# Adaptive-norm transformer block: delta-rule and stick-breaking attention, gated feed-forward

A Trainium2 kernel in Tile, and a series of changes to it. Each change is traced through the code, then its result is given.

`run_jobs` streams each weight matrix through `raw` tiles, splits every tile into `wh` and `wl` on Activation and DVE, and accumulates three matmuls per slice and output block in two `acc` banks of a job. After each k slice it calls `pump`, which emits some steps of the oldest generator in `chains`: first four `gdn_chain`, then four `sb_chain`. Large tiles share the six `s16` slots of pool `big`; chain temporaries share the `h2` slots, and a tile takes its slot at its first write. Tile derives the waits for data from the tracked accesses, and `order()` additionally keeps PE in program order from the end of the outer steps to `unorder()`. A second `run_jobs` applies the gates, the projections and the feed-forward part.

## The inputs

The reference program's inputs, by name, type and shape:

~~~text
x: float32 [1, 256, 2048]
c: float32 [1, 2048]
w_mod: float32 [1, 2048, 12288]
b_mod: float32 [1, 12288]
norm1_w: float32 [1, 2048]
w_in: float32 [1, 2048, 18464]
q_norm_w: float32 [1, 128]
k_norm_w: float32 [1, 128]
conv_w: float32 [1, 4, 6144]
a_log: float32 [1, 16]
dt_bias: float32 [1, 16]
o_norm_w: float32 [1, 128]
p_a: float32 [1, 2048, 2048]
p_b: float32 [1, 2048, 2048]
w_out: float32 [1, 2048, 2048]
norm2_w: float32 [1, 2048]
w_gate: float32 [1, 2048, 5632]
w_up: float32 [1, 2048, 5632]
w_down: float32 [1, 5632, 2048]
~~~

## The kernel

This version passes the check below. Parts that the changes do not touch are left out, as marked.

~~~python
from collections import deque
from contextlib import ExitStack
import numpy as np
import concourse.bass as bass
import concourse.tile as tile
from concourse import mybir
F32 = mybir.dt.float32
F32R = mybir.dt.float32r
AF = mybir.ActivationFunctionType
ALU = mybir.AluOpType
AX = mybir.AxisListType
PSUM = bass.MemoryType.PSUM
P = 128
D = 2048
T = 256
NB = T // P
KT = D // P
H = 16
HG = 4
NG = H // HG
DFF = 5632
EPS = 1e-6
RAWS = 6
PUMP_G2 = 1.4
PUMP_GL = 1.1
PUMP_S = 1.0
PUMP_GA = 1.6
BGF = 120
AHEAD = 2
H2 = 5
F_G = 1
F_BV = 1
ORD = 1
ORD2 = 0
LEVELS = (2, 4, 8, 16, 32)
ISD = float(128 ** -0.5)
OFF_SBQ, OFF_SBK, OFF_SBV = 0, 2048, 4096
OFF_GQ, OFF_GK, OFF_GV = 6144, 8192, 10240
OFF_Z, OFF_BA, OFF_GA, OFF_GB = 12288, 14336, 14368, 16416
def shape_constants():
    r = np.arange(P)[:, None]
    c = np.arange(P)[None, :]
    q = np.arange(64)[None, :]
    cols = [
        (r == c),
        np.ones((P, P)),
        (r <= c),
        (r > c),
# ... lines 49 to 53 left out
    cols += [((r // s) == 2 * (q // s)) for s in LEVELS]
    return np.ascontiguousarray(np.concatenate([np.asarray(m, np.float32) for m in cols], axis=1))
class Job:
    def __init__(self, w, c0, act, done, kt=KT, chan=False, pump=2, hooks=None, before=None, tag="acc", kb=0):
        self.w, self.c0, self.act, self.done = w, c0, act, done
        self.kt, self.chan, self.pump = kt, chan, pump
        self.hooks = hooks or {}
        self.before = before
        self.tag, self.kb = tag, kb
def body(tc, cst, x, c, w_mod, b_mod, norm1_w, w_in, q_norm_w, k_norm_w, conv_w, a_log, dt_bias,
         o_norm_w, p_a, p_b, w_out, norm2_w, w_gate, w_up, w_down, out, dbg=None):
    nc = tc.nc
    ctx = ExitStack()
    x, w_mod, b_mod, w_in, p_a, p_b, w_out, w_gate, w_up, w_down, out, conv_w = (
        t[0] for t in (x, w_mod, b_mod, w_in, p_a, p_b, w_out, w_gate, w_up, w_down, out, conv_w))
    xv = x.rearrange("(b p) d -> p b d", p=P)
    cp = ctx.enter_context(tc.tile_pool(name="cp", bufs=1))
    wp = ctx.enter_context(tc.tile_pool(name="wp", bufs=1))
    big = ctx.enter_context(tc.tile_pool(name="big", bufs=6))
    ps = ctx.enter_context(tc.tile_pool(name="ps", bufs=4, space=PSUM))
    def bank(name, tag="ms"):
        return ps.tile([P, 512], F32, tag=tag, name=name)
    def s16(name, dt=F32):
        return big.tile([P, 16, T], dt, tag="s16", name=name)
    def mm(o, lhsT, rhs, start=True, stop=True):
        nc.tensor.matmul(o, lhsT=lhsT, rhs=rhs, start=start, stop=stop, skip_group_check=True)
    def tt(o, a, b, op):
        nc.vector.tensor_tensor(out=o, in0=a, in1=b, op=op)
    def stt(o, a, s, b, op0, op1, **kw):
        nc.vector.scalar_tensor_tensor(out=o, in0=a, scalar=s, in1=b, op0=op0, op1=op1, **kw)
    def act(o, i, f, **kw):
        nc.scalar.activation(out=o, in_=i, func=f, **kw)
    def f32(t):
        return t.bitcast(F32)
    cs = cp.tile([P, 8 * P + 64 * len(LEVELS)], F32, name="cs")
    nc.sync.dma_start(out=cs, in_=cst)
    ident, ones, triU, triL, negtriL, negones, maskS, m1 = (cs[:, i * P:(i + 1) * P] for i in range(8))
    xmask = [cs[:, 8 * P + 64 * i:8 * P + 64 * (i + 1)] for i in range(len(LEVELS))]
    rmask = cp.tile([P, 4, P], F32R, name="rmask")
    for i, m in enumerate((triU, negtriL, negones, ones)):
        nc.scalar.copy(out=rmask[:, i], in_=m)
    triUr, negtriLr, negonesr, onesr = (rmask[:, i] for i in range(4))
    xm = [m.bitcast(mybir.dt.uint32) for m in xmask]
    def tr(o, i):
        nc.tensor.transpose(o, i, ident)
    rows = cp.tile([P, P], F32, name="rows")
    crow = cp.tile([96, 2, P], F32, name="crow")
# ... lines 101 to 106 left out
    nc.sync.dma_start(out=rows[50:51], in_=o_norm_w)
    act(rows[32:48], rows[32:48], AF.Silu)
    cols = cp.tile([P, 64], F32, name="cols")
    pb = bank("pb_cols")
    tr(pb[:, 0:P], rows)
    nc.vector.tensor_copy(out=cols, in_=pb[:, 0:64])
    n1c, n2c, cc = cols[:, 0:16], cols[:, 16:32], cols[:, 32:48]
    onc = cols[:, 50:51]
    qkw = cp.tile([P, 2], F32, name="qkw")
    nc.vector.tensor_scalar(out=qkw[:, 0:1], in0=cols[:, 48:49], scalar1=ISD, scalar2=None, op0=ALU.mult)
    nc.vector.tensor_copy(out=qkw[:, 1:2], in_=cols[:, 49:50])
    half = cp.tile([P, 16], F32, name="half")
    nc.gpsimd.memset(half, -0.5)
    def rsqrt(o, i):
        nc.gpsimd.tensor_tensor(out=o, in0=i, in1=half[:, 0:o.shape[-1]], op=ALU.pow)
    def mod_steps(i, acc, tag, width, bufs):
# ... lines 123 to 127 left out
        def load(n):
            k, j = parts[n]
            t = wp.tile([P, width], F32, tag=tag, name=f"wm{i}_{n}", bufs=bufs)
            nc.sync.dma_start(out=t, in_=w_mod[k * P:(k + 1) * P, v0 + j:v0 + j + width])
            tiles[n] = t
        load(0)
        for n, (k, j) in enumerate(parts):
# ... lines 135 to 137 left out
            stt(acc[:, j:j + width], t, cc[:, k:k + 1], acc[:, j:j + width], ALU.mult, ALU.add)
            yield
    def mod_cols(acc, o):
        for j in range(2):
            b = bank("pb_mod")
            for i in range(8):
                k = 8 * j + i
                mm(b[:, i * 64:(i + 1) * 64], acc[:, k * P:(k + 1) * P], ones[:, 0:64])
            nc.vector.tensor_copy(out=o[:, 8 * j:8 * j + 8], in_=b[:, 0:512:64])
            yield
    def mod_bcast(acc, o, pool):
        for j in range(4):
            sl = slice(j * 512, (j + 1) * 512)
            hi = pool.tile([P, 512], F32R, tag="c2", name="bch", bufs=4)
            lo = pool.tile([P, 512], F32R, tag="c2", name="bcl", bufs=4)
            nc.scalar.copy(out=hi, in_=acc[:, sl])
            tt(lo, acc[:, sl], f32(hi), ALU.subtract)
            yield
            b = bank("pb_bc")
            mm(b, onesr, hi, True, False)
            mm(b, onesr, lo, False, True)
            nc.scalar.copy(out=o[:, sl], in_=b)
            yield
    chains = deque()
    tph = {}
    credit = [0.0]
    def pump(n):
        credit[0] = min(credit[0] + n, 3.0) if n < 100 else n
        n = int(credit[0])
        credit[0] -= n
        while n > 0 and chains:
            try:
                next(chains[0])
                n -= 1
            except StopIteration:
                chains.popleft()
    def drain():
        while chains:
            pump(1000)
    background = deque()
    def pump_bg(n=1):
        while n > 0 and background and "tp" in tph:
            try:
                next(background[0])
                n -= 1
            except StopIteration:
                background.popleft()
    guard = []
    def order():
        if ORD:
            g = tc.manual_schedule(engines={mybir.EngineType.PE})
            g.__enter__()
            guard.append(g)
    def unorder():
        while guard:
            guard.pop().__exit__(None, None, None)
    def run_jobs(jobs, bg_every=0, outer=(), bg_from=0):
        steps = [(j, q) for group in outer for q in range(group[0].kt // 2) for j in group]
        n_outer = len(steps)
        steps += [(j, q) for j in jobs for q in range(j.kt // 2)]
        ns = len(steps)
        raws, splits = {}, {}
        def load(n):
            j, q = steps[n]
            r = wp.tile([P, 2, 512], F32, tag="raw", name="raw", bufs=RAWS)
            nc.sync.dma_start(out=r, in_=j.w[j.kb * P + q * 256:j.kb * P + (q + 1) * 256, j.c0:j.c0 + 512].rearrange("(k p) n -> p k n", p=P))
            raws[n] = r
        def split(n):
            r = raws.pop(n)
            wh = wp.tile([P, 2, 512], F32R, tag="wh", name="wh", bufs=3)
            wl = wp.tile([P, 2, 512], F32R, tag="wl", name="wl", bufs=3)
            nc.scalar.copy(out=wh, in_=r)
            tt(wl, r, f32(wh), ALU.subtract)
            splits[n] = (wh, wl)
        for n in range(min(RAWS - 1, ns)):
            load(n)
        for n in range(AHEAD):
            split(n)
        tick = 0
        for n, (j, q) in enumerate(steps):
            if n + RAWS - 1 < ns:
                load(n + RAWS - 1)
            if n == n_outer and (outer or ORD2):
                order()
            if n + AHEAD < ns:
                split(n + AHEAD)
            if q == 0:
                if j.before:
                    j.before()
                j.acc = [bank("acc", j.tag) for _ in range(2)]
            wh, wl = splits.pop(n)
            acc = j.acc
            for kk in range(2):
                k = q * 2 + kk
                if k in j.hooks:
                    j.hooks[k]()
                ah, al = j.act()
                ka = j.kb + k
                first, last = k == 0, k == j.kt - 1
                if j.chan:
                    for cb in range(4):
                        o = acc[cb // 2][:, (cb % 2) * T:(cb % 2 + 1) * T]
                        s = slice(cb * P, (cb + 1) * P)
                        mm(o, wh[:, kk, s], ah[:, ka], first and cb % 2 == 0, False)
                        mm(o, wh[:, kk, s], al[:, ka], False, False)
                        mm(o, wl[:, kk, s], ah[:, ka], False, last)
                else:
                    for b in range(NB):
                        s = slice(b * P, (b + 1) * P)
                        mm(acc[b], ah[:, ka, s], wh[:, kk], first, False)
                        mm(acc[b], al[:, ka, s], wh[:, kk], False, False)
                        mm(acc[b], ah[:, ka, s], wl[:, kk], False, last)
                if n < n_outer and sums:
                    next(sums[0], None)
                    if tick % 3 == 0:
                        next(sums[0], None)
                pump(j.pump)
                tick += 1
                if bg_every and tick >= bg_from and tick % bg_every == 0:
                    pump_bg()
            if q == j.kt // 2 - 1:
                j.done(acc)
    tps_cm = tc.tile_pool(name="tps", bufs=1, reuse_waits="tile")
    tps = tps_cm.__enter__()
    acc01 = big.tile([P, 2, D], F32, tag="s16", name="acc01")
    accb = big.tile([P, 2, D], F32, tag="s16", name="accb")
# ... lines 264 to 266 left out
    mcols = cp.tile([P, 4, KT], F32, name="mcols")
    pieces = ((0, 4), (4, 4), (8, 4), (12, 2), (14, 2))
    def u_sums(pi):
# ... lines 270 to 272 left out
        for g in range(KT // kg):
            t = tps.tile([P, 2, kg, cn], F32, tag="smod", name="smod", bufs=9)
            for n, v0 in enumerate((D, 0)):
                nc.gpsimd.dma_start(out=t[:, n], in_=w_mod[g * kg * P:(g + 1) * kg * P, v0 + c0:v0 + c0 + cn]
                                    .rearrange("(k p) n -> p k n", p=P))
            for kk in range(kg):
                k = kg * g + kk
                a = (acc01, accb)[k % 2][:, :, c0:c0 + cn]
                if k == 1:
                    nc.vector.tensor_scalar(out=a, in0=t[:, :, kk], scalar1=cc[:, k:k + 1], scalar2=None, op0=ALU.mult)
                else:
                    stt(a, t[:, :, kk], cc[:, k:k + 1], a, ALU.mult, ALU.add)
            yield
        kr = slice(k0, k0 + kn)
        pm = bank("pb_mod")
# ... lines 288 to 293 left out
        nc.vector.tensor_copy(out=mcols[:, 1, kr], in_=pm[:, 256:256 + 64 * kn:64])
        yield
    sums = [u_sums(0)]
    for _ in range(8):
        next(sums[0])
    xs = big.tile([P, NB, D], F32, tag="s16", name="xs")
    nc.sync.dma_start(out=xs, in_=xv)
    wba = tps.tile([P, KT, 32], F32, name="wba")
    nc.sync.dma_start(out=wba, in_=w_in[:, OFF_BA:OFF_BA + 32].rearrange("(k p) n -> p k n", p=P))
    for i in range(2):
        nc.sync.dma_start(out=crow[:, i], in_=conv_w.rearrange("a (k p) -> (a k) p", p=P)[i * 96:(i + 1) * 96])
    adt = cp.tile([P, 2, H], F32, name="adt")
    nc.sync.dma_start(out=adt[:, 0], in_=a_log.partition_broadcast(P))
    nc.sync.dma_start(out=adt[:, 1], in_=dt_bias.partition_broadcast(P))
    cw = cp.tile([P, 2, 96], F32, name="cw")
# ... lines 309 to 313 left out
    ss = cp.tile([P, 4, 8], F32, name="ss")
# ... lines 315 to 318 left out
    rstd1 = cp.tile([P, 2], F32, name="rstd1")
# ... lines 320 to 329 left out
    wbah = tps.tile([P, KT, 32], F32R, name="wbah")
    wbal = tps.tile([P, KT, 32], F32R, name="wbal")
    nc.scalar.copy(out=wbah, in_=wba)
    tt(wbal, wba, f32(wbah), ALU.subtract)
    uh, ul = s16("uh", F32R), s16("ul", F32R)
    uact = lambda: (uh, ul)
    pba = []
    def u_piece(pi):
# ... lines 338 to 340 left out
        if pi + 1 < len(pieces):
            sums.append(u_sums(pi + 1))
        for k in range(k0, k0 + kn, 2):
            for i in range(2):
# ... lines 345 to 348 left out
            tt(ul[:, k2], xT[:, k2], f32(uh[:, k2]), ALU.subtract)
        if not pba:
            pba.append(bank("pb_ba"))
        o = pba[0][0:32, 0:T]
# ... lines 353 to 356 left out
    beta = cp.tile([P, NB, H], F32, name="beta")
    gt = cp.tile([P, NB, H], F32, name="gt")
    gth = cp.tile([P, NB, H], F32R, name="gth")
    gtl = cp.tile([P, NB, H], F32R, name="gtl")
    egc = cp.tile([P, NB, H], F32, name="egc")
    edec = cp.tile([P, H], F32, name="edec")
    def gdn_scalars():
        baT = cp.tile([32, T], F32, name="baT")
# ... lines 365 to 368 left out
        ba = cp.tile([P, NB, 32], F32, name="ba")
        nc.vector.tensor_copy(out=ba, in_=pt[:, 0:64].rearrange("p (b n) -> p b n", b=NB))
        gs = cp.tile([P, 4, NB, H], F32, name="gs")
        ea = cp.tile([P, H], F32, name="ea")
# ... lines 373 to 391 left out
    def bc(v, n=P):
        return v.unsqueeze(2).to_broadcast([P, v.shape[1], n])
    def mid(v, n):
        return v.unsqueeze(1).to_broadcast([P, n, v.shape[1]])
    def four(b):
        return b.rearrange("p (h n) -> p h n", h=4)
    def conv_done(dst, blk, part=None):
        def done(acc):
            if part is not None:
                for i in range(2):
                    tt(part[:, i], acc[i], part[:, i], ALU.add)
                acc = [part[:, i] for i in range(2)]
            for cb in range(4):
                ch = blk * 4 + cb
                src = acc[cb // 2][:, (cb % 2) * T:(cb % 2 + 1) * T]
                d = dst[:, cb]
                w = lambda tap: cwv[:, tap * 48 + ch:tap * 48 + ch + 1]
                act(d, src, AF.Copy, scale=w(3))
                for tap in (2, 1, 0):
                    s = 3 - tap
                    stt(d[:, s:], src[:, :T - s], w(tap), d[:, s:], ALU.mult, ALU.add)
            act(dst, dst, AF.Silu)
        return done
    GDN_ORDER = ("K0 D0 K1 KK0 D1 T0 V0 X0 KK1 Q0 T1 X0 V1 Q0 A0 X0 X1 Q0 Q1 B0 X0 X1 A1 Q0 Q1 B1 X0 X1 . Q0 Q1 . "
                 "Y0 X1 . W0 Q1 . U0 X1 . S0 Q1 . S1 Y1 O0 . W1 R1 . U1 . . O1 . E1").split()
    def gdn_chain(g, qT, kT, vT):
        hs = slice(g * HG, (g + 1) * HG)
        wA, wB = (big.tile([P, 4, 1024], F32, tag="s16", name=f"gw{i}") for i in range(2))
# ... lines 420 to 424 left out
        X = wB[:, 2, 0:512].rearrange("p (s n) -> p s n", n=64)
# ... lines 426 to 428 left out
        rr = tp.tile([P, 2, 16], F32, tag="rr", name="rr", bufs=2)
        r = rr[:, 1]
        rq, rk = r[:, 0:8], r[:, 8:16]
        co = tp.tile([P, 3, 8], F32, tag="co", name="co", bufs=2)
        brk, nbrk2, bge = co[:, 0], co[:, 1], co[:, 2, 0:4]
        sso = tp.tile([P, 4, 8], F32, tag="sso", name="sso", bufs=2)
        flat = lambda t: t.rearrange("p s n -> p (s n)")
        h2 = lambda n, dt=F32: four(tp.tile([P, 512], dt, tag="h2", name=n, bufs=H2))
# ... lines 437 to 440 left out
        def gates(c):
            Gh, Gl = h2("Gh", F32R), h2("Gl", F32R)
            for h in range(HG):
                hh = g * HG + h
                if F_G:
                    act(Gh[:, h], triL, AF.Copy, scale=f32(gth)[:, c, hh:hh + 1])
                    act(Gl[:, h], triL, AF.Copy, scale=f32(gtl)[:, c, hh:hh + 1])
            if not F_G:
                tt(Gh, mid(triL, HG), bc(f32(gth)[:, c, hs]), ALU.mult)
                tt(Gl, mid(triL, HG), bc(f32(gtl)[:, c, hs]), ALU.mult)
            hold["G", c] = Gh, Gl
        def step(op, c):
# ... lines 453 to 560 left out
            elif (op, c) == ("O", 0):
                b = bank("pb_o0")
                for h in range(HG):
                    mm(ph(b, h), attT[:, h], u0[:, h])
                j = h2("sqj")
                for h in range(HG):
                    act(j[:, h], ph(b, h), AF.Square, accum_out=sso[:, 0, h:h + 1])
                nc.scalar.copy(out=obp[:, 0, g * 512:(g + 1) * 512], in_=b)
            elif (op, c) == ("S", 1):
                b = bank("pb_ks")
                for h in range(HG):
                    mm(ph(b, h), kT[:, h, P:], hold["S"][:, h])
                t1 = h2("t1")
                tt(t1, four(b), bc(bge), ALU.mult)
                tt(bv[:, HG:], bv[:, HG:], t1, ALU.add)
            elif op == "R":
                b = bank("pb_qs")
                for h in range(HG):
                    mm(ph(b, h), qT[:, h, P:], hold["S"][:, h])
                hold["o"] = o1 = h2("o1")
                tt(o1, four(b), bc(egc[:, 1, hs]), ALU.mult)
            elif (op, c) == ("U", 1):
                b = bank("pb_u1")
                for h in range(HG):
                    mm(ph(b, h), U[:, HG + h], bv[:, HG + h])
                hold["u1"] = u1 = h2("u1")
                nc.scalar.copy(out=u1, in_=four(b))
            elif (op, c) == ("O", 1):
# ... lines 589 to 592 left out
                tt(o1, four(b), o1, ALU.add)
                j = h2("sqj")
                for h in range(HG):
                    act(j[:, h], o1[:, h], AF.Square, accum_out=sso[:, 0, HG + h:HG + h + 1])
            elif op == "E":
# ... lines 598 to 602 left out
                stt(sso[:, 3], sso[:, 2], ISD, rq, ALU.mult, ALU.mult)
                dst0, dst1 = (obp[:, i, g * 512:(g + 1) * 512] for i in range(2))
                o1 = hold["o"]
                for h in range(HG):
                    sl = slice(h * P, (h + 1) * P)
                    act(dst0[:, sl], dst0[:, sl], AF.Copy, scale=sso[:, 3, h:h + 1])
                    act(dst1[:, sl], o1[:, h], AF.Copy, scale=sso[:, 3, HG + h:HG + h + 1])
            else:
                raise ValueError(op)
        gates(0)
        yield
        yield
        for o in GDN_ORDER:
            if o != ".":
                step(o[:-1], int(o[-1]))
            yield
    def open_phase():
        tps_cm.__exit__(None, None, None)
        tph["cm"] = tc.tile_pool(name="tpa", bufs=1, reuse_waits="tile")
        tph["tp"] = tph["cm"].__enter__()
        tph["obp"] = big.tile([P, NB, D], F32, tag="s16", name="obp")
        gdn_scalars()
    part = []
    def park(i):
        def done(acc):
            if not part:
                part.append(big.tile([P, 4, 2, 512], F32, tag="s16", name="part"))
            for n in range(2):
                nc.scalar.copy(out=part[0][:, i, n], in_=acc[n])
        return done
    jobs = []
    outer = ([], [])
    for g in range(NG):
        tl = {}
        def begin(tl=tl):
            if "tp" not in tph:
                return
            while len(chains) > 1:
                pump(1)
            for i, n in enumerate("qkv"):
                tl[n] = tph["tp"].tile([P, HG, T], F32, tag=f"t4{i}", name=f"g{n}", bufs=2)
        for i, n in enumerate("qkv"):
            def done(acc, tl=tl, n=n, i=i, g=g, begin=begin):
                if g == 0 and n == "q":
                    open_phase()
                    begin()
                conv_done(tl[n], i * 4 + g, part[0][:, i] if g == 1 else None)(acc)
                if n == "v":
                    chains.append(gdn_chain(g, tl["q"], tl["k"], tl["v"]))
            c0 = (OFF_GQ, OFF_GK, OFF_GV)[i] + g * 512
            tag = "ms" if n == "v" else "acc"
            piece_hook = lambda lo, hi: {k0: (lambda pi=pi: u_piece(pi)) for pi, (k0, _) in enumerate(pieces)
                                         if n == "q" and lo <= k0 < hi}
            bf = begin if i == 0 else None
            if g == 0:
                outer[1].append(Job(w_in, c0, uact, done, chan=True, pump=0, before=bf, tag=tag, hooks=piece_hook(8, 16)))
            elif g == 1:
                outer[0].append(Job(w_in, c0, uact, park(i), kt=8, chan=True, pump=0, tag=tag, hooks=piece_hook(0, 8)))
                jobs.append(Job(w_in, c0, uact, done, kt=8, kb=8, chan=True, pump=PUMP_G2, before=bf))
            else:
                jobs.append(Job(w_in, c0, uact, done, chan=True, pump=PUMP_G2 if g == 2 else PUMP_GL, before=bf))
    oa = {}
    def sb_chain(g, qs, ks, vs):
        if g == 0:
            oa["h"], oa["l"] = s16("oah", F32R), s16("oal", F32R)
            tc.keep_in_program_order(nc.scalar.preload_act_table_set("natural_log_exp_and_others"))
        tp = tph["tp"]
        w = big.tile([P, 4, 1024], F32, tag="s16", name="sbw")
        qT, kT = (w[:, i].rearrange("p (h t) -> p h t", h=HG) for i in range(2))
        rest = w[:, 2:4].rearrange("p a b -> p (a b)")
        s8 = tp.tile([P, 2, 16], F32, tag="rr", name="s8", bufs=2)
        h2 = lambda n, dt=F32: tp.tile([P, 512], dt, tag="h2", name=n, bufs=H2)
        for i, t in enumerate((qs, ks)):
            for b in range(NB):
                j = h2("sqj")
                for h in range(HG):
                    n = i * 8 + b * HG + h
                    act(j[:, h * P:(h + 1) * P], t[:, b, h * P:(h + 1) * P], AF.Square, accum_out=s8[:, 0, n:n + 1])
            yield
        nc.vector.tensor_scalar(out=s8[:, 0], in0=s8[:, 0], scalar1=1.0 / P, scalar2=EPS, op0=ALU.mult, op1=ALU.add)
        rsqrt(s8[:, 1], s8[:, 0])
        yield
        def scale(i, b):
            t = (qs, ks)[i]
            n = i * 8 + b * HG
            tt(four(t[:, b]), four(t[:, b]), bc(s8[:, 1, n:n + HG]), ALU.mult)
        order = ((0, 0), (1, 0), (0, 1), (1, 1))
        scale(*order[0])
        yield
        for n, (i, b) in enumerate(order):
            if n < 3:
                scale(*order[n + 1])
            yield
            t, o = ((qs, qT), (ks, kT))[i]
            pt = bank("pb_sq")
            for h in range(HG):
                tr(pt[:, h * P:(h + 1) * P], t[:, b, h * P:(h + 1) * P])
            act(o[:, :, b * P:(b + 1) * P], four(pt), AF.Copy, scale=qkw[:, i:i + 1])
            yield
        W3 = T + P
        hold = {}
        def logits(h):
# ... lines 705 to 709 left out
            SP = rest[:, par * W3:(par + 1) * W3]
            ls = rest[:, (2 + par) * W3:(3 + par) * W3]
            a = h2("a")[:, 0:W3]
            act(a, zz, AF.Abs)
            act(a, a, AF.Exp, scale=-1.0)
# ... lines 715 to 718 left out
            stt(ls, zz, 0.0, a, ALU.min, ALU.subtract)
            SPh = h2("SPh", F32R)[:, 0:W3]
            SPl = h2("SPl", F32R)[:, 0:W3]
            nc.scalar.copy(out=SPh, in_=SP)
            tt(SPl, SP, f32(SPh), ALU.subtract)
            hold["s", h] = SPh, SPl, ls
        def after(h):
            SPh, SPl, ls = hold.pop(("s", h))
            pa_ = bank("pb_af")
# ... lines 728 to 730 left out
            mm(pa_[:, P:T], negonesr, SPl[:, T:W3], False, True)
            wt = h2("wt")[:, 0:W3]
            tt(wt, pa_[:, 0:W3], ls, ALU.add)
            act(wt, wt, AF.Exp)
            dw = wt.rearrange("p (b t) -> p b t", b=3)[:, 0:3:2, :]
            tt(dw, dw, mid(maskS, 2), ALU.mult)
            hold["w", h] = wt
        def values(h):
            wt = hold.pop(("w", h))
            po = bank("pb_oa")
            hc = slice(h * P, (h + 1) * P)
            mm(po[:, 0:T], vs[:, 0, hc], wt[:, 0:T], True, False)
            mm(po[:, P:T], vs[:, 1, hc], wt[:, T:W3], False, True)
            hh = g * HG + h
            nc.scalar.copy(out=oa["h"][:, hh], in_=po[:, 0:T])
            tt(oa["l"][:, hh], po[:, 0:T], f32(oa["h"][:, hh]), ALU.subtract)
        for n in range(HG + 1):
            for f, h, gap in ((logits, n, 3), (values, n - 1, 2), (after, n, 2)):
                if 0 <= h < HG:
                    f(h)
                    for _ in range(gap):
                        yield
    for g in range(NG):
        tl = {}
        def begin(tl=tl):
            while len(chains) > 1:
                pump(1)
            for i, n in enumerate("qkv"):
                tl[n] = tph["tp"].tile([P, NB, 512], F32, tag=f"t4{i}", name=f"s{n}", bufs=2)
        for i, n in enumerate("qkv"):
            def done(acc, tl=tl, n=n, g=g):
                for b in range(NB):
                    nc.scalar.copy(out=tl[n][:, b], in_=acc[b])
                if n == "v":
                    chains.append(sb_chain(g, tl["q"], tl["k"], tl["v"]))
            jobs.append(Job(w_in, (OFF_SBQ, OFF_SBK, OFF_SBV)[i] + g * 512, uact, done, pump=PUMP_S if g else PUMP_GL,
                            before=begin if i == 0 else None))
    def mod_col_task(i, slot):
        acc = tph["tp"].tile([P, D], F32, tag="macc", name="macc", bufs=1)
        yield from mod_steps(i, acc, "mraw", 1024, 2)
        yield from mod_cols(acc, mcols[:, slot])
    background.append(mod_col_task(3, 3))
    background.append(mod_col_task(4, 2))
    st = {}
    def ga_begin():
        st["ga"] = big.tile([P, NB, D], F32, tag="s16", name="ga")
    def ga_done(n):
        def done(acc):
            for b in range(NB):
                act(st["ga"][:, b, n * 512:(n + 1) * 512], acc[b], AF.Sigmoid)
        return done
    for n in range(4):
        jobs.append(Job(w_in, OFF_GA + n * 512, uact, ga_done(n), pump=PUMP_GA, before=ga_begin if n == 0 else None,
                        hooks={14: drain} if n == 1 else None))
    run_jobs(jobs, bg_every=4, outer=outer, bg_from=BGF)
    drain()
    pump_bg(1000)
    unorder()
    tph["cm"].__exit__(None, None, None)
    tpc = tc.tile_pool(name="tpc", bufs=1, reuse_waits="tile")
    tq = tpc.__enter__()
    jobs = []
    def pa_done(n):
        def done(acc):
            for b in range(NB):
                d = st["ga"][:, b, n * 512:(n + 1) * 512]
                tt(d, acc[b], d, ALU.mult)
        return done
    for n in range(4):
        jobs.append(Job(p_a, n * 512, lambda: (oa["h"], oa["l"]), pa_done(n)))
    def split_out(o_h, o_l, pt, k0, b, scale=None):
        oh = o_h[:, k0:k0 + 4, b * P:(b + 1) * P]
        ol = o_l[:, k0:k0 + 4, b * P:(b + 1) * P]
        if scale is None:
            nc.scalar.copy(out=oh, in_=four(pt))
            tt(ol, four(pt), f32(oh), ALU.subtract)
        else:
            act(oh, four(pt), AF.Copy, scale=scale)
            stt(ol, four(pt), scale, f32(oh), ALU.mult, ALU.subtract)
    def transpose_chain(src, o_h, o_l, k0, scale=None):
        for b in range(NB):
            pt = bank("pb_tr")
            for i in range(4):
                tr(pt[:, i * P:(i + 1) * P], src(b)[:, i * P:(i + 1) * P])
            yield
            split_out(o_h, o_l, pt, k0, b, scale)
            yield
    def z_begin():
        st["obh"], st["obl"] = s16("obh", F32R), s16("obl", F32R)
    def z_done(n):
        def done(acc):
            for b in range(NB):
                zs = tq.tile([P, 512], F32, tag="c2", name="zs", bufs=4)
                act(zs, acc[b], AF.Silu)
                d = tph["obp"][:, b, n * 512:(n + 1) * 512]
                tt(d, d, zs, ALU.mult)
            chains.append(transpose_chain(lambda b: tph["obp"][:, b, n * 512:(n + 1) * 512], st["obh"], st["obl"], n * 4, onc))
        return done
    for n in range(4):
        jobs.append(Job(w_in, OFF_Z + n * 512, uact, z_done(n), pump=1, before=z_begin if n == 0 else None))
    def gb_begin():
        st["gb"] = big.tile([P, NB, D], F32, tag="s16", name="gb")
    def gb_done(n):
        def done(acc):
            for b in range(NB):
                act(st["gb"][:, b, n * 512:(n + 1) * 512], acc[b], AF.Sigmoid)
        return done
    for n in range(4):
        jobs.append(Job(w_in, OFF_GB + n * 512, uact, gb_done(n), pump=1, before=gb_begin if n == 0 else None))
    def pb_begin():
        drain()
        st["mh"], st["ml"] = s16("mh", F32R), s16("ml", F32R)
    def pb_done(n):
        def done(acc):
            for b in range(NB):
                d = st["gb"][:, b, n * 512:(n + 1) * 512]
                tt(d, acc[b], d, ALU.mult)
                tt(d, d, st["ga"][:, b, n * 512:(n + 1) * 512], ALU.add)
            chains.append(transpose_chain(lambda b: st["gb"][:, b, n * 512:(n + 1) * 512], st["mh"], st["ml"], n * 4))
        return done
    for n in range(4):
        jobs.append(Job(p_b, n * 512, lambda: (st["obh"], st["obl"]), pb_done(n), pump=1,
                        before=pb_begin if n == 0 else None))
    def gate_task(i, key):
        acc = tq.tile([P, D], F32, tag="macc2", name="macc2", bufs=1)
        yield from mod_steps(i, acc, "mraw", 1024, 2)
        st[key] = tq.tile([P, D], F32, tag="gbc", name=key, bufs=1)
        yield from mod_bcast(acc, st[key], tq)
    background.append(gate_task(2, "g1"))
    def wo_begin():
        st["h"] = big.tile([P, NB, D], F32, tag="s16", name="h")
        nc.sync.dma_start(out=st["h"], in_=xv)
        pump_bg(1000)
    def wo_done(n):
        def done(acc):
            for b in range(NB):
                sl = slice(n * 512, (n + 1) * 512)
                t = tq.tile([P, 512], F32, tag="c2", name="wt2", bufs=4)
                tt(t, acc[b], st["g1"][:, sl], ALU.mult)
                hd = st["h"][:, b, sl]
                tt(hd, hd, t, ALU.add)
                act(t, hd, AF.Square, accum_out=ss[:, 2, b * 4 + n:b * 4 + n + 1])
        return done
    for n in range(4):
        jobs.append(Job(w_out, n * 512, lambda: (st["mh"], st["ml"]), wo_done(n), pump=1,
                        before=wo_begin if n == 0 else None, hooks={12: drain} if n == 0 else None))
    def ffn_begin():
        r2 = cp.tile([P, 4], F32, name="r2")
        nc.vector.tensor_reduce(out=r2[:, 0:2], in_=ss[:, 2].rearrange("p (b n) -> p b n", b=2), axis=AX.X, op=ALU.add)
        nc.vector.tensor_scalar(out=r2[:, 2:4], in0=r2[:, 0:2], scalar1=1.0 / D, scalar2=EPS, op0=ALU.mult, op1=ALU.add)
        rstd2 = cp.tile([P, 2], F32, name="rstd2")
# ... lines 882 to 884 left out
        hn = big.tile([P, NB, D], F32, tag="s16", name="hn")
# ... lines 886 to 888 left out
        one = cp.tile([P, 2], F32, name="one")
        nc.gpsimd.memset(one, 1.0)
        norm_apply(hn, mcols[:, 2], mcols[:, 3], st["u2h"], st["u2l"])
        background.append(gate_task(5, "g2"))
    def norm_apply(src, A, B, oh, ol):
        for j in range(KT // 2):
# ... lines 895 to 899 left out
            uf = tq.tile([P, 2, T], F32, tag="c2", name="uf2", bufs=4)
            for i in range(2):
                k = 2 * j + i
                if i == 0:
                    act(uf[:, i], pt[:, i * T:(i + 1) * T], AF.Identity, scale=A[:, k:k + 1], bias=B[:, k:k + 1])
                else:
                    nc.vector.tensor_scalar(out=uf[:, i], in0=pt[:, i * T:(i + 1) * T], scalar1=A[:, k:k + 1],
                                            scalar2=B[:, k:k + 1], op0=ALU.mult, op1=ALU.add)
            nc.scalar.copy(out=oh[:, 2 * j:2 * j + 2], in_=uf)
            tt(ol[:, 2 * j:2 * j + 2], uf, f32(oh[:, 2 * j:2 * j + 2]), ALU.subtract)
    u2act = lambda: (st["u2h"], st["u2l"])
    for part, (f0, nf) in enumerate(((0, 6), (6, 5))):
        def half_begin(part=part):
            if part == 0:
                ffn_begin()
            fb = [big.tile([P, 4, 1024], F32R, tag="s16", name=f"ff{i}") for i in range(3)]
            st["fb"] = fb
        class FF:
            def __init__(self, fb, lo):
                self.fb, self.lo = fb, lo
            def at(self, k):
                n, i = divmod(k, 8)
                return self.fb[n], i
            def __getitem__(self, key):
                _, k, s = key
                j = self.lo * 24 + (k.start if isinstance(k, slice) else k)
                n, i = divmod(j, 16)
                v = self.fb[n].rearrange("p a b -> p (a b)").rearrange("p (k t) -> p k t", t=T)
                if isinstance(k, slice):
                    return v[:, i:i + 4, s]
                return v[:, i, s]
        def g_done(f):
            def done(acc):
                st["sg"] = []
                for b in range(NB):
                    t = tq.tile([P, 512], F32, tag="sg", name="sg", bufs=4)
                    act(t, acc[b], AF.Silu)
                    st["sg"].append(t)
            return done
        def up_done(f):
            def done(acc):
                sg = st["sg"]
                for b in range(NB):
                    tt(sg[b], acc[b], sg[b], ALU.mult)
                fh, fl = FF(st["fb"], 0), FF(st["fb"], 1)
                chains.append(transpose_chain(lambda b: sg[b], fh, fl, f * 4))
            return done
        for f in range(nf):
            c0 = (f0 + f) * 512
            jobs.append(Job(w_gate, c0, u2act, g_done(f), pump=1, before=half_begin if f == 0 else None))
            jobs.append(Job(w_up, c0, u2act, up_done(f), pump=1))
        def dn_begin(part=part):
            if part == 0:
                pump_bg(1000)
        def dn_done(n, part):
            def done(acc):
                sl = slice(n * 512, (n + 1) * 512)
                for b in range(NB):
                    t = tq.tile([P, 512], F32, tag="c2", name="dt", bufs=4)
                    tt(t, acc[b], st["g2"][:, sl], ALU.mult)
                    hd = st["h"][:, b, sl]
                    tt(hd, hd, t, ALU.add)
                    if part:
                        nc.sync.dma_start(out=out[b * P:(b + 1) * P, sl], in_=hd)
            return done
# ... lines 965 to 974 left out
_INS = ['x', 'c', 'w_mod', 'b_mod', 'norm1_w', 'w_in', 'q_norm_w', 'k_norm_w', 'conv_w', 'a_log', 'dt_bias',
        'o_norm_w', 'p_a', 'p_b', 'w_out', 'norm2_w', 'w_gate', 'w_up', 'w_down']
def kernel(**inputs):
# ... lines 978 to 982 left out
    for name, a in feed:
        arrays[f"in_{name}"] = a
        args.append(nc.dram_tensor(f"in_{name}", a.shape, mybir.dt.from_np(a.dtype), kind="ExternalInput").ap())
    o = nc.dram_tensor("out_0", (1, T, D), F32, kind="ExternalOutput").ap()
# ... lines 987 to 991 left out
~~~

## The check

Each version is built for the chip and then run in the instruction-level simulator with its race detector on. The run must end, and the outputs must be finite and agree with the reference within bounds. A version can fail by a data race (a PSUM bank conflict among them), a semaphore race, a deadlock, NaN or inf, wrong values, a read of memory that it has not written, or a refusal by the build. The simulator fills memory that was never written with NaN and refuses most reads of bytes that still belong to an earlier tile. Tile gives a tile its slot at its first write; tiles of one tag take their slots in the order in which the code first writes them, while other ready work may be reordered; a deadlock over slots is found when the kernel is built.

## Change 1, to the kernel above

~~~diff
--- before.py
+++ after.py
@@ -25,12 +25,14 @@
 PUMP_GL = 1.1
 PUMP_S = 1.0
 PUMP_GA = 1.6
+NZ = 2
 BGF = 120
 AHEAD = 2
 H2 = 5
 F_G = 1
 F_BV = 1
-ORD = 1
+ORD = ("PE","Activation","DVE")
+MID = 1
 ORD2 = 0
 LEVELS = (2, 4, 8, 16, 32)
 ISD = float(128 ** -0.5)
@@ -219,7 +221,7 @@
                 load(n + RAWS - 1)
             if n == n_outer and (outer or ORD2):
                 order()
-            if n + AHEAD < ns:
+            if not MID and n + AHEAD < ns:
                 split(n + AHEAD)
             if q == 0:
                 if j.before:
@@ -228,6 +230,8 @@
             wh, wl = splits.pop(n)
             acc = j.acc
             for kk in range(2):
+                if MID and kk and n + AHEAD < ns:
+                    split(n + AHEAD)
                 k = q * 2 + kk
                 if k in j.hooks:
                     j.hooks[k]()
@@ -772,6 +776,21 @@
     background.append(mod_col_task(3, 3))
     background.append(mod_col_task(4, 2))
     st = {}
+    def z_done(n):
+        def done(acc):
+            for b in range(NB):
+                if n < NZ:
+                    zs = tph["tp"].tile([P, 512], F32, tag="h2", name="zs", bufs=H2)
+                else:
+                    zs = tq.tile([P, 512], F32, tag="c2", name="zs", bufs=4)
+                act(zs, acc[b], AF.Silu)
+                d = tph["obp"][:, b, n * 512:(n + 1) * 512]
+                tt(d, d, zs, ALU.mult)
+            if n >= NZ:
+                z_turn(n)
+        return done
+    for n in range(NZ):
+        jobs.append(Job(w_in, OFF_Z + n * 512, uact, z_done(n), pump=PUMP_GA, hooks={14: drain} if n == NZ - 1 else None))
     def ga_begin():
         st["ga"] = big.tile([P, NB, D], F32, tag="s16", name="ga")
     def ga_done(n):
@@ -780,8 +799,7 @@
                 act(st["ga"][:, b, n * 512:(n + 1) * 512], acc[b], AF.Sigmoid)
         return done
     for n in range(4):
-        jobs.append(Job(w_in, OFF_GA + n * 512, uact, ga_done(n), pump=PUMP_GA, before=ga_begin if n == 0 else None,
-                        hooks={14: drain} if n == 1 else None))
+        jobs.append(Job(w_in, OFF_GA + n * 512, uact, ga_done(n), pump=PUMP_GA, before=ga_begin if n == 0 else None))
     run_jobs(jobs, bg_every=4, outer=outer, bg_from=BGF)
     drain()
     pump_bg(1000)
@@ -817,17 +835,12 @@
             yield
     def z_begin():
         st["obh"], st["obl"] = s16("obh", F32R), s16("obl", F32R)
-    def z_done(n):
-        def done(acc):
-            for b in range(NB):
-                zs = tq.tile([P, 512], F32, tag="c2", name="zs", bufs=4)
-                act(zs, acc[b], AF.Silu)
-                d = tph["obp"][:, b, n * 512:(n + 1) * 512]
-                tt(d, d, zs, ALU.mult)
-            chains.append(transpose_chain(lambda b: tph["obp"][:, b, n * 512:(n + 1) * 512], st["obh"], st["obl"], n * 4, onc))
-        return done
-    for n in range(4):
-        jobs.append(Job(w_in, OFF_Z + n * 512, uact, z_done(n), pump=1, before=z_begin if n == 0 else None))
+        for n in range(NZ):
+            z_turn(n)
+    def z_turn(n):
+        chains.append(transpose_chain(lambda b: tph["obp"][:, b, n * 512:(n + 1) * 512], st["obh"], st["obl"], n * 4, onc))
+    for n in range(NZ, 4):
+        jobs.append(Job(w_in, OFF_Z + n * 512, uact, z_done(n), pump=1, before=z_begin if n == NZ else None))
     def gb_begin():
         st["gb"] = big.tile([P, NB, D], F32, tag="s16", name="gb")
     def gb_done(n):
~~~

The change moves the first NZ z jobs ahead of the ga jobs, with zs from h2 and the drain hook on the last, defers their transposes to z_begin, and issues split mid-step. Two things are to be checked: whether every gdn_chain write of obp precedes z_done's multiply, and whether each zs gets an h2 slot without waiting on work ordered behind it.

Apart from `z_done`'s own, the printed writes of `obp` belong to `gdn_chain`, the last of them in step E. `chains` is a FIFO, `pump` steps only `chains[0]`, and every sb `begin` runs `while len(chains) > 1:`, so from the second sb group on the one chain left is an sb_chain. All gdn steps are emitted before the z jobs, and `tt(d, d, zs, ALU.mult)` follows them as a tracked dependency. `z_begin` starts the transposes after both multiplies.

The last sb_chain takes 12 steps up to `logits(0)` and 28 for its heads. Job z 0 pumps 16 × 1.6 = 25.6, so `z_done(0)` is emitted within the three steps of `logits(2)`. Of the h2 tiles written so far, later calls read only what `hold` carries: `SPh` and `SPl` of head 2 and `wt` of head 1. Two of five h2 slots remain for the two `zs`, and each `zs` ends with its own `tt`.

`z_done(0)` needs no s16 slot. The chain's 40 steps end by pump 26, inside z job 1, so `sbw` is finished before `ga_done(0)` first writes `ga`. `ORD` is only tested for truth, and `split(n + AHEAD)` still precedes step n + 2.

Verdict: it passes the check.

Result: the version passed the check.

## Change 2, to the kernel above

~~~diff
--- before.py
+++ after.py
@@ -24,7 +24,6 @@
 PUMP_G2 = 1.4
 PUMP_GL = 1.1
 PUMP_S = 1.0
-PUMP_GA = 1.6
 BGF = 120
 AHEAD = 2
 H2 = 5
@@ -678,7 +677,7 @@
                 for h in range(HG):
                     n = i * 8 + b * HG + h
                     act(j[:, h * P:(h + 1) * P], t[:, b, h * P:(h + 1) * P], AF.Square, accum_out=s8[:, 0, n:n + 1])
-            yield
+                yield
         nc.vector.tensor_scalar(out=s8[:, 0], in0=s8[:, 0], scalar1=1.0 / P, scalar2=EPS, op0=ALU.mult, op1=ALU.add)
         rsqrt(s8[:, 1], s8[:, 0])
         yield
@@ -780,8 +779,7 @@
                 act(st["ga"][:, b, n * 512:(n + 1) * 512], acc[b], AF.Sigmoid)
         return done
     for n in range(4):
-        jobs.append(Job(w_in, OFF_GA + n * 512, uact, ga_done(n), pump=PUMP_GA, before=ga_begin if n == 0 else None,
-                        hooks={14: drain} if n == 1 else None))
+        jobs.append(Job(w_in, OFF_GA + n * 512, uact, ga_done(n), pump=PUMP_S, before=ga_begin if n == 0 else None))
     run_jobs(jobs, bg_every=4, outer=outer, bg_from=BGF)
     drain()
     pump_bg(1000)
~~~

The change makes sb_chain yield after each block's squares, runs the ga jobs at PUMP_S, and removes their drain hook. Two things are to be checked: whether the last sb_chain's final read of sbw is emitted before the PE-ordered matmuls that need the acc banks ga_done(0) frees, and whether s8 is completely written before its tensor_scalar reads it.

`sb_chain` now spends 4 steps on squares, 1 on `rsqrt`, 1 on the first `scale` and 8 on transposes, so `logits(0)` is step 15 and `after(3)` is step 39. Its `tt(wt, pa_[:, 0:W3], ls, ALU.add)` is the final read of `sbw`. The chain is appended just before ga job 0. Two ga jobs give 32 pumps of 1.0, hence 32 steps, and no hook drains the rest. The first matmul of ga job 2 is therefore emitted ahead of the `mm` into `pa_` of `after(3)`.

That first matmul needs an acc bank. All four belong to ga jobs 0 and 1. `ga_done(0)` must write `ga`, which needs an s16 slot, and six are held by `uh`, `ul`, `obp`, `oah`, `oal` and `sbw`. Five are read by later jobs; `sbw` waits for `after(3)`, whose `mm` stands behind the waiting matmul. `order()` keeps PE in the emitted order, and the Trainium skill (TensorE: Matmul & The Clock Gate) states that MATMULs start in program order, so the circle closes.

The s8 columns `i * 8 + b * HG + h` cover 0 to 15 before the `tensor_scalar`, so that place holds. The build finds a deadlock.

Verdict: it deadlocks.

Result: the version deadlocked.

~~~text
DeadlockException: Deadlock detected!
Tile wm2_2_8769 (needed by I-8770, InstDMACopy from kernel.py::130) is waiting for a slot of tag 'mraw' of pool 'wp' (bufs=2); all of that tag's slots are held by wm2_0_8710, wm2_1_8712.
Tile ga_7885 (needed by I-8102, InstActivation from kernel.py::84) is waiting for a slot of tag 's16' of pool 'big' (bufs=6); all of that tag's slots are held by oah_5919, oal_5920, obp_1678, sbw_7894, uh_209, ul_210.
Tile acc_8323 (needed by I-8325, InstMatmult from kernel.py::78) is waiting for a slot of tag 'acc' (without tag= or offset=, a tile's tag is its name) of pool 'ps' (bufs=4); all of that tag's slots are held by acc_7886, acc_7887, acc_8110, acc_8111.
[cut]
~~~

## Change 3, to the kernel above

~~~diff
--- before.py
+++ after.py
@@ -30,7 +30,8 @@
 H2 = 5
 F_G = 1
 F_BV = 1
-ORD = 1
+ORD = ("PE","Activation","DVE")
+MID = 1
 ORD2 = 0
 LEVELS = (2, 4, 8, 16, 32)
 ISD = float(128 ** -0.5)
@@ -185,7 +186,7 @@
     guard = []
     def order():
         if ORD:
-            g = tc.manual_schedule(engines={mybir.EngineType.PE})
+            g = tc.manual_schedule(engines={getattr(mybir.EngineType, e) for e in ORD})
             g.__enter__()
             guard.append(g)
     def unorder():
@@ -219,7 +220,7 @@
                 load(n + RAWS - 1)
             if n == n_outer and (outer or ORD2):
                 order()
-            if n + AHEAD < ns:
+            if not MID and n + AHEAD < ns:
                 split(n + AHEAD)
             if q == 0:
                 if j.before:
@@ -228,6 +229,8 @@
             wh, wl = splits.pop(n)
             acc = j.acc
             for kk in range(2):
+                if MID and kk and n + AHEAD < ns:
+                    split(n + AHEAD)
                 k = q * 2 + kk
                 if k in j.hooks:
                     j.hooks[k]()
~~~

The change extends order() from PE alone to PE, Activation and DVE, and moves split between a step's two k slices. Two things are to be checked: whether the last sb_chain's Activation and DVE work on sbw precedes ga_done(0)'s write of ga in program order, and whether wh and wl for each step are produced before its matmuls within three slots.

The last `sb_chain` is appended just before ga job 0, and its step 13 is `logits(0)`. Sixteen pumps of 1.6 make 25.6, so `ga_done(0)` is emitted while the chain stands within the three steps of `logits(2)`. `logits(3)` is step 32 and `after(3)` step 37; the hook `{14: drain}` sits in ga job 1, later still. Work on `sbw` on Activation and DVE therefore follows the first write of `ga` in program order.

That write, the `AF.Sigmoid`, needs an s16 slot. The six are held by `uh`, `ul`, `obp`, `oah`, `oal` and `sbw`, and the first five serve later jobs. `sbw` cannot be released before `logits(3)` runs `stt(ls, zz, 0.0, a, ALU.min, ALU.subtract)`. Its `a` comes from `act(a, zz, AF.Abs)`, an Activation instruction now held behind the Sigmoid. The Sigmoid waits for `sbw`, and `sbw` waits for an instruction behind the Sigmoid.

The splits alone are sound: step n emits `split(n + 2)`, and steps n, n + 1 and n + 2 fill three slots. Yet their `nc.scalar.copy(out=wh, in_=r)` queues behind the Sigmoid too, so the six `raw` slots stay held and the loads stop.

Verdict: it deadlocks.

Result: the version deadlocked.

~~~text
DeadlockException: Deadlock detected!
Tile wm2_2_8769 (needed by I-8770, InstDMACopy from kernel.py::132) is waiting for a slot of tag 'mraw' of pool 'wp' (bufs=2); all of that tag's slots are held by wm2_0_8710, wm2_1_8712.
Tile raw_8244 (needed by I-8245, InstDMACopy from kernel.py::204) is waiting for a slot of tag 'raw' (without tag= or offset=, a tile's tag is its name) of pool 'wp' (bufs=6); all of that tag's slots are held by raw_8057, raw_8089, raw_8112, raw_8155, raw_8180, raw_8221.
Tile ga_7881 (needed by I-8153, InstActivation from kernel.py::86) is waiting for a slot of tag 's16' of pool 'big' (bufs=6); all of that tag's slots are held by oah_5915, oal_5916, obp_1678, sbw_7890, uh_209, ul_210.
If the tiles on a line above must be live at the same time, raise bufs= for their tag or give some of them another tag.
[cut]
~~~

## Change 4, to the kernel above

This one passes the check and is taken as given; a later change starts from it.

~~~diff
--- before.py
+++ after.py
@@ -780,8 +780,7 @@
                 act(st["ga"][:, b, n * 512:(n + 1) * 512], acc[b], AF.Sigmoid)
         return done
     for n in range(4):
-        jobs.append(Job(w_in, OFF_GA + n * 512, uact, ga_done(n), pump=PUMP_GA, before=ga_begin if n == 0 else None,
-                        hooks={14: drain} if n == 1 else None))
+        jobs.append(Job(w_in, OFF_GA + n * 512, uact, ga_done(n), pump=PUMP_GA, before=ga_begin if n == 0 else None))
     run_jobs(jobs, bg_every=4, outer=outer, bg_from=BGF)
     drain()
     pump_bg(1000)
~~~

## Change 5, on top of change 1

~~~diff
--- before.py
+++ after.py
@@ -187,7 +187,7 @@
     guard = []
     def order():
         if ORD:
-            g = tc.manual_schedule(engines={mybir.EngineType.PE})
+            g = tc.manual_schedule(engines={getattr(mybir.EngineType, e) for e in ORD})
             g.__enter__()
             guard.append(g)
     def unorder():
~~~

The change makes order() hold every engine named in ORD, so Activation and DVE join PE in program order from the end of the outer steps. Two things are to be checked: whether all sb_chain work on sbw precedes ga_done(0)'s first write of ga on each held engine, and whether z_done(0)'s zs can take an h2 slot without instructions queued behind it.

The z jobs 0 and 1 stand between the last sb job and ga job 0 and give 32 pumps of 1.6, or 51.2 steps. The last `sb_chain` has 40; `after(3)`, with the final read of `sbw`, is step 37 and is emitted by pump 24. The hook `{14: drain}` on z job 1 comes after 30 pumps. `ga_done(0)` follows pump 48, so on PE, Activation and DVE every access of `sbw` stands ahead of the `AF.Sigmoid`. `uh`, `ul`, `obp`, `oah` and `oal` keep five s16 slots, and `ga` takes the sixth.

`z_done(0)` follows pump 16, that is 25.6 steps, within the three steps of `logits(2)`. Of the five h2 slots, `SPh` and `SPl` of head 2 and `wt` of head 1 have readers behind it. Head 2's `a` was last read by `stt(ls, zz, 0.0, a, ALU.min, ALU.subtract)`, ahead of it. Two slots are thus released by instructions in front, and in the code the first `zs` is read by its `tt` before the second is written. The accumulators come from earlier matmuls, and `obp` was written by finished chains. At `z_done(1)` the chain is over and holds no h2 tile.

Verdict: it passes the check.

Result: the version passed the check.

## Change 6, on top of change 4

~~~diff
--- before.py
+++ after.py
@@ -780,7 +780,7 @@
                 act(st["ga"][:, b, n * 512:(n + 1) * 512], acc[b], AF.Sigmoid)
         return done
     for n in range(4):
-        jobs.append(Job(w_in, OFF_GA + n * 512, uact, ga_done(n), pump=PUMP_GA, before=ga_begin if n == 0 else None))
+        jobs.append(Job(w_in, OFF_GA + n * 512, uact, ga_done(n), pump=PUMP_S, before=ga_begin if n == 0 else None))
     run_jobs(jobs, bg_every=4, outer=outer, bg_from=BGF)
     drain()
     pump_bg(1000)
~~~

The change lowers the pump rate of the four ga jobs from PUMP_GA to PUMP_S, with no drain hook among them. Two things are to be checked: whether the last sb_chain's final read of sbw is emitted before the third ga job's matmuls, which need acc banks that ga_done(0) frees, and whether the drain() after run_jobs finishes every chain before tpa closes.

The last `sb_chain` is appended just before ga job 0 and runs alone: 12 steps, then `logits(0)` at step 13, `logits(3)` at step 32 and `after(3)` at step 37. The final read of `sbw` is `tt(wt, pa_[:, 0:W3], ls, ALU.add)` in `after(3)`. At `PUMP_S` a tick emits one step, so ga jobs 0 and 1 emit 32. `after(3)` is emitted at k = 4 of ga job 2, behind that job's first matmul.

That matmul needs an acc bank, and the four banks are held by ga jobs 0 and 1. Job 0's pair is freed when `ga_done(0)` writes `ga`. The write needs an s16 slot, and `uh`, `ul`, `obp`, `oah`, `oal` and `sbw` hold all six. Only `sbw` is not wanted by a later job, and it waits for the `mm` into `pa_` of `after(3)`. `order()` keeps PE in program order, so this `mm` stands behind the waiting matmul, and the circle is closed.

The later `drain()` loops `while chains:` before `tph["cm"].__exit__`, so every chain is emitted before tpa closes. That place holds, but emission there cannot move PE work forward, and the build finds a deadlock.

Verdict: it deadlocks.

Result: the version deadlocked.

~~~text
DeadlockException: Deadlock detected!
Tile wm2_2_8769 (needed by I-8770, InstDMACopy from kernel.py::131) is waiting for a slot of tag 'mraw' of pool 'wp' (bufs=2); all of that tag's slots are held by wm2_0_8710, wm2_1_8712.
Tile ga_7885 (needed by I-8111, InstActivation from kernel.py::85) is waiting for a slot of tag 's16' of pool 'big' (bufs=6); all of that tag's slots are held by oah_5919, oal_5920, obp_1678, sbw_7894, uh_209, ul_210.
Tile acc_8337 (needed by I-8339, InstMatmult from kernel.py::79) is waiting for a slot of tag 'acc' (without tag= or offset=, a tile's tag is its name) of pool 'ps' (bufs=4); all of that tag's slots are held by acc_7886, acc_7887, acc_8119, acc_8120.
[cut]
~~~
